# A change to a kernel

A Trainium2 kernel in raw Bass. Each change is traced through the code before it is run; then its result is given, and at the end why.

## The inputs

From the reference program:

~~~python
D_MODEL = 1024
BATCH = 1
SEQ = 256
DEPTH = 2
HEAD_DIM = 64
D_FF = 2816
MACARON_WEIGHT = 0.5
NORM_EPS = 1e-6
QBLK = 128
GATHER_QBLK = 16
NEG_INF = -1e30
FORCE_SCORE = 1e9
REL_BUCKETS = 32
REL_MAX_DIST = 1024
A_SLOT = 0
C_SLOT = 8
D_SLOT = 16
REL_SLOTS = 24
A_HEADS = 8
A_KV_HEADS = 2
A_WINDOW = 128
B_HEADS = 8
MLA_Q_RANK = 256
MLA_KV_RANK = 128
MLA_NOPE = 64
MLA_ROPE = 32
MLA_V = 64
ROPE_THETA = 10000.0
C_HEADS = 8
C_KV_HEADS = 2
CMP_BLOCK = 32
CMP_STRIDE = 16
CMP_HIDDEN = 256
SEL_BLOCK = 64
SEL_TOPK = 8
NSA_WINDOW = 256
D_HEADS = 8
MOBA_BLOCK = 256
MOBA_TOPK = 3
AB_COLS = (A_HEADS * HEAD_DIM, A_KV_HEADS * HEAD_DIM, A_KV_HEADS * HEAD_DIM, MLA_Q_RANK, MLA_KV_RANK, MLA_ROPE)
CD_COLS = (C_HEADS * HEAD_DIM,) + (C_KV_HEADS * HEAD_DIM,) * 6 + (3 * C_HEADS,) + (D_HEADS * HEAD_DIM,) * 3
AB_OUT = A_HEADS * HEAD_DIM + B_HEADS * MLA_V
CD_OUT = C_HEADS * HEAD_DIM + D_HEADS * HEAD_DIM
kernel_name = 'hybrid_swa_mla_nsa_moba_macaron'
def setup_inputs(seed: int = 0) -> dict:
    key = jax.random.key(seed)
    keys = iter(jax.random.split(key, 64))
    def normal(shape, scale):
        return scale * jax.random.normal(next(keys), shape, jnp.float32)
    def dense(fan_in, fan_out):
        return normal((fan_in, fan_out), fan_in ** -0.5)
    def gain(n):
        return 1.0 + normal((n,), 0.05)
    def add_ffn(d, prefix):
        d[prefix + '_pre'] = gain(D_MODEL)
        d[prefix + '_post'] = gain(D_MODEL)
        d[prefix + '_wg'] = dense(D_MODEL, D_FF)
        d[prefix + '_wu'] = dense(D_MODEL, D_FF)
        d[prefix + '_wd'] = dense(D_FF, D_MODEL)
    d = {}
    d['x'] = normal((BATCH, SEQ, D_MODEL), 1.0)
    d['rel_bias_table'] = normal((REL_BUCKETS, REL_SLOTS), 0.3)
    add_ffn(d, 'l0_ffn1')
    d['l0_mix_pre'] = gain(D_MODEL)
    d['l0_mix_post'] = gain(D_MODEL)
    d['l0_w_in'] = dense(D_MODEL, sum(AB_COLS))
    d['l0_sinks'] = normal((A_HEADS,), 0.5)
    d['l0_mla_q_norm'] = gain(MLA_Q_RANK)
    d['l0_mla_w_uq'] = dense(MLA_Q_RANK, B_HEADS * (MLA_NOPE + MLA_ROPE))
    d['l0_mla_kv_norm'] = gain(MLA_KV_RANK)
    d['l0_mla_w_ukv'] = dense(MLA_KV_RANK, B_HEADS * (MLA_NOPE + MLA_V))
    d['l0_w_out'] = dense(AB_OUT, D_MODEL)
    add_ffn(d, 'l0_ffn2')
    add_ffn(d, 'l1_ffn1')
    d['l1_mix_pre'] = gain(D_MODEL)
    d['l1_mix_post'] = gain(D_MODEL)
    d['l1_w_in'] = dense(D_MODEL, sum(CD_COLS))
    d['l1_nsa_pe_k'] = normal((CMP_BLOCK, HEAD_DIM), 0.3)
    d['l1_nsa_pe_v'] = normal((CMP_BLOCK, HEAD_DIM), 0.3)
    d['l1_nsa_wk1'] = dense(CMP_BLOCK * HEAD_DIM, CMP_HIDDEN)
    d['l1_nsa_wk2'] = dense(CMP_HIDDEN, HEAD_DIM)
    d['l1_nsa_wv1'] = dense(CMP_BLOCK * HEAD_DIM, CMP_HIDDEN)
    d['l1_nsa_wv2'] = dense(CMP_HIDDEN, HEAD_DIM)
    d['l1_w_out'] = dense(CD_OUT, D_MODEL)
    add_ffn(d, 'l1_ffn2')
    return d
def setup_inputs(seed=0):
    import zlib
    import numpy as np
    out = dict(_drawn_inputs(seed))
    spreads = {}
    factors = {'l0_sinks': 7.022,
     'l0_ffn2_post': 3.419,
     'l1_ffn1_post': 3.712,
     'l1_nsa_pe_k': 5.097,
     'l1_ffn2_pre': 2.966,
     'l1_ffn2_post': 4.397,
     'l1_mix_post': 3.24}
    for name, (base, spread) in spreads.items():
        noise = np.random.default_rng([zlib.crc32(name.encode()), seed]).standard_normal(out[name].shape)
        drawn = base * np.exp(spread * noise) if base else spread * noise
        out[name] = jnp.asarray(drawn.astype(out[name].dtype))
    for name, factor in factors.items():
        out[name] = (out[name] * factor).astype(out[name].dtype)
    return out
~~~

## The kernel

This version passes the check below. Parts that the changes do not touch are left out, as marked.

~~~python
import math
from contextlib import ExitStack
import numpy as np
import concourse.bass as bass
from concourse import mybir
F32 = mybir.dt.float32
F32R = mybir.dt.float32r
ALU = mybir.AluOpType
ACT = mybir.ActivationFunctionType
AX = mybir.AxisListType.X
P = 128
PART = P // 2
SEQ = 256
TILES = SEQ // P
D = 1024
# ... lines 16 to 20 left out
HEADS = 8
# ... lines 22 to 24 left out
CMP_BLOCK, CMP_STRIDE, CMP_HID = 32, 16, 256
NCMP = (SEQ - CMP_BLOCK) // CMP_STRIDE + 1
CPAD = 16
# ... lines 28 to 37 left out
FC = FB // P
PEEL = 3
MAIN = KD * 512
DOWN = FC * D
# ... lines 42 to 53 left out
def trunk(nc, a, out):
# ... lines 55 to 81 left out
            return True, 2 * n + WITH_MAIN[n].index(i) + 1
        return False, sum(len(sizes) - 2 for sizes in FIRST_PIECES[:n]) + sum(j not in WITH_MAIN[n] for j in range(i)) + 1
    job_counts = [("ka", 1), ("lat", 3), ("qa", 2), ("kvk", 1), ("ks", 1), ("kvv", 1), ("qc", 2),
                  ("kw", 1), ("qd", 2), ("kd", 2)]
    job_base, n = {}, 0
    for name, k in job_counts:
        job_base[name] = n
        n += k
    XT_GROUPS = ((0,), (1, 2), (3, 4), (5, 6, 7))
    TURNS = {name: i for i, name in enumerate(("norm1", "out0", "norm2", "norm3", "norm4", "out1", "norm5"))}
    proj_base = {"w_in0": 0, "w_in1": 2 * len(MIX0_BLOCKS)}
    rstd_base, n = {}, 0
    for name, k in [("pre0", 2), ("post0", 2), ("pre1", 2), ("lat", 4), ("post1", 2), ("pre2", 2), ("post2", 2),
                    ("pre3", 2), ("post3", 2), ("pre4", 2), ("post4", 2), ("pre5", 2), ("post5", 2)]:
        rstd_base[name] = n
        n += k
    n_rstd = n
    ss_of, n = {}, 0
    for name, r in rstd_base.items():
        for i in range(4 if name == "lat" else 2):
            ss_of[r + i] = n
            n += 2 if name.startswith("post") else 1
    n_ss = n
    OUT = {"w_in0": [4, 8, 10], "up": [12, 16], "w_in1": [20, 22, 28, 30, 32, 34]}
    ATT = {"swa": 0, "mla": 1, "slc": 2, "win": 3, "moba": 4}
    UNITS = TILES * HEADS
    LAST_BASE = 2 * UNITS
    LAST_STEPS = ([(("slc", 0, hh), ("win", 0, hh)) for hh in range(HEADS)] + [(("slc", 1, hh),) for hh in range(HEADS)] +
                  [((name, t, hh),) for hh in range(HEADS) for name, t in (("win", 1), ("moba", 0))] +
                  [(("moba", 1, hh),) for hh in range(HEADS)])
    ALL_STEPS = LAST_BASE + len(LAST_STEPS)
    OUT_AT = {("swa", 0): 1, ("swa", 1): 2, ("mla", 0): 3, ("mla", 1): 4, ("cmp", 0): 5, ("cmp", 1): 6, ("slc", 0): 7,
              ("win", 0): 8, ("slc", 1): 9, ("win", 1): 10, ("moba", 0): 11, ("moba", 1): 12}
    HEAD_BANK = {("swa", 0): 6, ("swa", 1): 7, ("mla", 0): 6, ("mla", 1): 7, ("cmp", 0): 6, ("cmp", 1): 7, ("slc", 0): 6,
                 ("win", 0): 7, ("slc", 1): 1, ("win", 1): 7, ("moba", 0): 6, ("moba", 1): 1}
    FREED_BY = {("mla", 0): ("swa", 0), ("mla", 1): ("swa", 1), ("slc", 0): ("cmp", 0), ("win", 0): ("cmp", 1),
                ("win", 1): ("win", 0), ("moba", 0): ("slc", 0), ("moba", 1): ("slc", 1)}
    LAG_T, LAG_V = 3, 5
    AHEAD = {"swa": 4, "slc": 5}
    with ExitStack() as ctx:
        def sb(name, shape, dt=F32):
            return ctx.enter_context(nc.sbuf_tensor(name, shape, dt))
        def sem(name):
            return ctx.enter_context(nc.semaphore(name))
        ps = ctx.enter_context(nc.psum_tensor("ps", [P, 8, 512], F32))
        with nc.sbuf_tensor("lead", [P, 2 * HEADS * SEQ + MAIN], F32) as lead:
            pass
        bias = sb("bias", [P, 2 * HEADS, SEQ])
        raw = sb("raw", [P, 2, MAIN])
        w_hi = sb("w_hi", [P, 2, MAIN], F32R)
        w_lo = sb("w_lo", [P, 2, MAIN], F32R)
        with nc.sbuf_tensor("mix_k", [P, 2 * DOWN], F32R) as mix_k:
            pass
        raw_down = sb("raw_down", [P, DOWN])
        down_hi = sb("down_hi", [P, DOWN], F32R)
        down_lo = sb("down_lo", [P, DOWN], F32R)
        x = sb("x", [P, TILES, D])
        with nc.sbuf_tensor("moba_k", [P, TILES, D], F32R) as moba_k:
            pass
        xn = sb("xn", [P, TILES, D])
        xt_hi = sb("xt_hi", [P, KD, SEQ], F32R)
        xt_lo = sb("xt_lo", [P, KD, SEQ], F32R)
        gpost = sb("gpost", [P, D])
        h = sb("h", [P, TILES, FB])
        ht_hi = sb("ht_hi", [P, FC, SEQ], F32R)
        ht_lo = sb("ht_lo", [P, FC, SEQ], F32R)
        with nc.sbuf_tensor("end_hi", [P, DOWN], F32R) as end_hi, nc.sbuf_tensor("end_lo", [P, DOWN], F32R) as end_lo, \
                nc.sbuf_tensor("end_ht", [P, 2, FC, SEQ], F32R) as end_ht:
            pass
        heads = sb("heads", [P, 2 * DOWN])
        logit = sb("logit", [P, 3, SEQ])
        probt = sb("probt", [P, 3, SEQ])
        ident = sb("ident", [P, P])
        causal = sb("causal", [P, SEQ])
        cmp_off = sb("cmp_off", [P, TILES, CPAD])
        cmp_ok = sb("cmp_ok", [P, TILES, CPAD])
        small = sb("small", [P, S_COLS])
        half = sb("half", [P, 1])
        spare = sb("spare", [P, 1])
        sumsq = sb("sumsq", [P, n_ss])
        meansq = sb("meansq", [P, n_rstd])
        rstd = sb("rstd", [P, n_rstd])
        low = sb("low", [P, len(ATT) * UNITS])
        total = sb("total", [P, len(ATT) * UNITS])
        share = sb("share", [P, len(ATT) * UNITS])
        cmp_low = sb("cmp_low", [P, TILES, HEADS])
        cmp_sum = sb("cmp_sum", [P, TILES, HEADS])
        neg_sinks = sb("neg_sinks", [P, HEADS])
        sink_exp = sb("sink_exp", [P, UNITS])
        gate = sb("gate", [P, TILES, 3 * HEADS])
        hid = sb("hid", [P, 2, 2 * NCMP])
        rows_dram = nc.dram_tensor("bias_rows", [SLOTS, ROW], F32, kind="Internal").ap()
        qk = heads[:, 0:10 * SEQ].rearrange("p (s c) -> p s c", s=10)
        val = heads[:, 10 * SEQ:14 * SEQ].rearrange("p (t c) -> p t c", t=TILES)
        val2 = heads[:, 14 * SEQ:16 * SEQ].rearrange("p (t a c) -> p t a c", t=TILES, a=2)
        raw_end = xn[:, :, :].rearrange("p t c -> p (t c)")
        end_ht_hi, end_ht_lo = end_ht[:, 0, :, :], end_ht[:, 1, :, :]
        gcol = small[:, 0:G_COLS]
        w2v = small[:, S_W2V:S_W2K].rearrange("p (k d) -> p k d", k=2)
        w2k = small[:, S_W2K:S_ROPE].rearrange("p (k a d) -> p k a d", k=2, a=2)
        rope_cs = small[:, S_ROPE:S_SINKS].rearrange("p (t c) -> p t c", t=TILES)
        sinks = small[:, S_SINKS:S_COLS]
        zeros = nc.const_aps.tensor(0.0, (P, P), F32)
        first = lead[:, 2 * HEADS * SEQ + MAIN - KD - KD * (SEQ + 512):]
        first_gain = first[:, 0:KD]
        first_chunks = first[:, KD:].rearrange("p (k c) -> p k c", k=KD)
        first_xt = first_chunks[:, :, 0:SEQ]
        stage = xn
        bias_rows = logit[0:SLOTS, :, :].rearrange("p t c -> p (t c)")[:, 0:ROW]
        attn = raw_down[:, :].rearrange("p (t c) -> p t c", t=TILES)
        latent = val2[:, :, :, :].rearrange("p t a c -> p t (a c)")[:, :, 0:MLA_KV + ROPE]
        stack_q = end_hi[:, :].rearrange("p (s c) -> p s c", s=HEADS)
        stack_k = end_lo[:, 0:4 * SEQ].rearrange("p (low g c) -> p low g c", low=2, g=2)
        mla_qt = bias[:, HEADS:2 * HEADS, :]
        mla_kt = qk
        lat_hi = down_hi[:, 0:3 * SEQ].rearrange("p (k t) -> p k t", k=3)
        lat_lo = down_lo[:, 0:3 * SEQ].rearrange("p (k t) -> p k t", k=3)
        hid_rows = gpost[:, 0:512].rearrange("p (a b j c) -> p a b j c", a=2, b=2, j=4)
        mix_q = end_hi[:, :].rearrange("p (s c) -> p s c", s=HEADS)
        sel_keys = mix_k[:, 0:DOWN].rearrange("p (low c) -> p low c", low=2)[:, :, 512:1024]\
            .rearrange("p low (g c) -> p low g c", g=2)
        win_keys = mix_k[:, DOWN:DOWN + 4 * SEQ].rearrange("p (low g c) -> p low g c", low=2, g=2)
        def both_keys(low_part, g, width):
            sel, win = sel_keys[:, low_part, g, 0:width], win_keys[:, low_part, g, 0:width]
            return bass.AP(tensor=sel.tensor, offset=sel.offset,
                           ap=[list(sel.ap[0]), [win.offset - sel.offset, 2], list(sel.ap[1])])
        moba_q = down_lo[:, :].rearrange("p (s c) -> p s c", s=HEADS)
        def moba_slots(i, par):
            lows = (down_hi[:, 1024 + 512 * par:1536 + 512 * par].rearrange("p (k c) -> p k c", k=2) if i == 0 else
                    (ht_hi, ht_lo)[par][:, :, :])
            return (moba_q[:, 4 * par + 2 * i:4 * par + 2 * i + 2, :],
                    moba_k[:, par, 512 * i:512 * i + 512].rearrange("p (k c) -> p k c", k=2), lows)
        def moba_keys(hh):
            _, hi, lo = moba_slots(hh // 4, hh % 2)
            return hi[:, hh % 4 // 2, :], lo[:, hh % 4 // 2, :]
        kcmp = end_ht[:, 0, 0, 0:4 * CPAD].rearrange("p (g low c) -> p g low c", g=2, low=2)
        kcmp_zero = end_ht[:, 0, 0, 0:4 * CPAD].bitcast(F32)
        hid_cols = probt[:, 0:2, :].rearrange("p a b -> p (a b)").rearrange("p (a b j c) -> p a b j c", a=2, b=2, j=4)
        mla_q = xn[:, :, 0:HEADS * MLA_K].rearrange("p t (h c) -> p t h c", h=HEADS)
        zk = logit[:, :, :].rearrange("p a b -> p (a b)")[:, 0:480].rearrange("p (m g c) -> p m g c", m=16, g=2)
        zv = heads[:, 8 * SEQ:8 * SEQ + 480].rearrange("p (m g c) -> p m g c", m=16, g=2)
        vcmp = h[:, :, :].rearrange("p g (a d) -> p g a d", a=4)
        branches = [flat.rearrange("p (h d) -> p h d", h=HEADS)
                    for flat in (h[:, :, :].rearrange("p t c -> p (t c)"), heads[:, 8 * SEQ:10 * SEQ])]
        hid_weights = bias[:, :, :].rearrange("p s c -> p (s c)").rearrange("p (m c) -> p m c", c=CMP_HID)
        def bias_of_slot(slot, keys):
            first = bias[:, slot, keys - 1:keys]
            return bass.AP(tensor=first.tensor, offset=first.offset, ap=[list(first.ap[0]), [-1, keys]])
        def latent_unit(u):
            return ATT["mla"] * UNITS <= u < (ATT["mla"] + 1) * UNITS
        def parts_of(u):
            if u < LAST_BASE:
                return ((("swa", "mla")[u // UNITS], u % UNITS // HEADS, u % HEADS),)
            return LAST_STEPS[u - LAST_BASE]
        def width_of(u):
            return sum(P * (t + 1) for _, t, _ in parts_of(u))
        def cols_of(u):
            at = 0
            for name, t, hh in parts_of(u):
                yield name, t, hh, slice(at, at + P * (t + 1)), column(name, t, hh)
                at += P * (t + 1)
        def column(name, t, hh):
            return UNITS * ATT[name] + HEADS * t + hh
        def units_by(u):
            return sum(len(parts_of(v)) for v in range(u + 1))
        def last_step(name, t):
            return max(u for u in range(ALL_STEPS) if (name, t, HEADS - 1) in parts_of(u))
        def own_bank(u):
            if u < UNITS * ATT["mla"]:
                return u % 6
            if latent_unit(u):
                return (1, 3, 4, 5, 2, 0)[(u - UNITS * ATT["mla"]) % 6]
            return (4, 5, 2, 0, 3)[(u - LAST_BASE) % 5]
        def score_bank(u):
            return ps[:, own_bank(u), SEQ:2 * SEQ]
# ... lines 257 to 263 stand in the diff
        def copied(u):
            mine = copied_by_act(u)
            return (pt_by_act if mine else pt_copied), sum(copied_by_act(v) == mine for v in range(u + 1))
# ... lines 267 to 273 stand in the diff
        first_hi, first_lo = sem("first_hi"), sem("first_lo")
        gate_landed, gate_hi = sem("gate_landed"), sem("gate_hi")
        small_landed, rows_landed = sem("small_landed"), sem("rows_landed")
        main_landed = [sem("main_landed0"), sem("main_landed1")]
        late_landed = [sem("late_landed0"), sem("late_landed1")]
        down_landed, end_landed = sem("down_landed"), sem("end_landed")
        gpost_landed = sem("gpost_landed")
        rows_stored, first_bias_landed, bias_landed = sem("rows_stored"), sem("first_bias_landed"), sem("bias_landed")
        main_hi, main_lo = sem("main_hi"), sem("main_lo")
        d_hi, d_lo = sem("d_hi"), sem("d_lo")
        end_ready, end_h, end_l = sem("end_ready"), sem("end_h"), sem("end_l")
        const_step, table_loaded = sem("const_step"), sem("table_loaded")
        ss_ready, ms_ready, rstd_ready = sem("ss_ready"), sem("ms_ready"), sem("rstd_ready")
        y_ready = sem("y_ready")
        y_scaled, x_new = sem("y_scaled"), sem("x_new")
        xt_ready, xt_h, xt_done = sem("xt_ready"), sem("xt_h"), sem("xt_done")
        t_ready, t_hi, t_done = sem("t_ready"), sem("t_hi"), sem("t_done")
        gu_ready, silu_done, h_ready = sem("gu_ready"), sem("silu_done"), sem("h_ready")
        ht_ready, ht_h, ht_l = sem("ht_ready"), sem("ht_h"), sem("ht_l")
        down_used = sem("down_used")
        rows_step = sem("rows_step")
        proj_ready, proj_out = sem("proj_ready"), sem("proj_out")
        up_ready, up_q_out, kv_out = sem("up_ready"), sem("up_q_out"), sem("kv_out")
        mla_turned, mla_q_done, mla_q_by_act = sem("mla_turned"), sem("mla_q_done"), sem("mla_q_by_act")
        lat_scaled, rope_turned, rope_out, rope_spread = sem("lat_scaled"), sem("rope_turned"), sem("rope_out"), sem("rope_spread")
        rope_step = sem("rope_step")
        scores_ready, logits_ready, probs_ready = sem("scores_ready"), sem("logits_ready"), sem("probs_ready")
        pt_ready, pt_copied, pt_by_act = sem("pt_ready"), sem("pt_copied"), sem("pt_by_act")
        pv_ready, head_out, share_step = sem("pv_ready"), sem("head_out"), sem("share_step")
        branch_added = sem("branch_added")
        sink_added, sink_done = sem("sink_added"), sem("sink_done")
        hid_landed = sem("hid_landed")
        hid_ready, hid_done, hid_turned = sem("hid_ready"), sem("hid_done"), sem("hid_turned")
        hid_summed, hid_low = sem("hid_summed"), sem("hid_low")
        hid_spread, hid_zero = sem("hid_spread"), sem("hid_zero")
        cmp_kv_ready, cmp_kv_done, vcmp_zero = sem("cmp_kv_ready"), sem("cmp_kv_done"), sem("vcmp_zero")
        cmp_s_ready, cmp_step, cmp_e, cmp_p_ready = sem("cmp_s_ready"), sem("cmp_step"), sem("cmp_e"), sem("cmp_p_ready")
        stack_hi, keys_doubled = sem("stack_hi"), sem("keys_doubled")
        mix_hi, mix_doubled, kcmp_hi = sem("mix_hi"), sem("mix_doubled"), sem("kcmp_hi")
        moba_hi, moba_doubled, moba_zeroed = sem("moba_hi"), sem("moba_doubled"), sem("moba_zeroed")
        neg_sinks_ready = sem("neg_sinks_ready")
        cmp_t_ready, cmp_t_done, cmp_o_ready = sem("cmp_t_ready"), sem("cmp_t_done"), sem("cmp_o_ready")
        gate_exp, gate_done = sem("gate_exp"), sem("gate_done")
        stored = sem("stored")
        block = ctx.enter_context(nc.Block())
        scale_a = -HEAD ** -0.5
        N_CONST = 9
        ROPE_K, ROPE_Q = 6, 18
        def main_view(buf, n, k, width):
            return buf[:, n % 2, k * 512:k * 512 + width]
        def wait_block_used(eng, n, g=lambda c, k: c):
            if n < 0:
                return
            s = next(s for s in reversed(STAGES) if first_block[s] <= n)
            m = n - first_block[s]
            if s in FFNS:
                eng.wait_ge(gu_ready, g(2 * (FFNS.index(s) * FBLOCKS + m + 1), 2))
            elif s == "l0_mix":
# ... lines 332 to 427 left out
        def _(sp):
# ... lines 429 to 443 left out
            def load_constants():
                sp.dma_start(bias_rows, a["bias_rows"]).then_inc(rows_landed, 16)
                sp.dma_start(small[:, :], a["small"]).then_inc(small_landed, 16)
                sp.dma_start(gpost[:, :], bass.AP(tensor=a[f"{STAGES[0]}_post"].tensor, offset=0, ap=[[0, P], [1, D]]))\
# ... lines 448 to 543 left out
        def _(pool):
# ... lines 545 to 550 left out
            step(pool.affine_select(out=ident[:, :], in_=ident[:, :], compare_op=ALU.not_equal, fill=1.0,
                                    base=0, pattern=[[-1, P]], channel_multiplier=1))
# ... lines 553 to 556 left out
            step(pool.affine_select(out=causal[:, P:SEQ], in_=causal[:, P:SEQ], compare_op=ALU.is_ge, fill=BIG,
                                    base=0, pattern=[[-1, P]], channel_multiplier=1))
            for m, fill in ((cmp_off, BIG), (cmp_ok, 0.0)):
                step(pool.affine_select(out=m[:, :, :], in_=m[:, :, :], compare_op=ALU.is_ge, fill=fill,
                                        base=1 - CMP_BLOCK, pattern=[[P, TILES], [-CMP_STRIDE, CPAD]],
# ... lines 562 to 623 left out
            for r in range(n_rstd):
# ... lines 625 to 645 left out
                if r == rstd_base["post4"]:
                    pool.wait_ge(rstd_ready, r)
                    pool.wait_ge(x_new, 4 * 4)
                    pool.memset(gpost[:, 0:512], 0.0).then_inc(hid_zero, 1)
# ... lines 650 to 672 left out
                if r == last_r:
                    pass
# ... lines 675 to 685 left out
        def _(act):
# ... lines 687 to 696 left out
            def load_gpost(s):
                act.dma_start(gpost[:, :], bass.AP(tensor=a[f"{s}_post"].tensor, offset=0, ap=[[0, P], [1, D]]))\
# ... lines 699 to 720 left out
            def turned_hi(name, t, gain=None, groups=range(len(XT_GROUPS))):
                base = TURNS[name]
                for i in groups:
                    group = XT_GROUPS[i]
                    act.wait_ge(xt_ready, 8 * base + 4 * t + i + 1)
# ... lines 726 to 802 left out
                    if u == 0:
                        act.wait_ge(rows_stored, 16)
                    src = ps[:, 6, :].rearrange("p (c t) -> p c t", c=FC)[:, :, t * P:(t + 1) * P]
                    act.activation(end_ht_hi[:, :, t * P:(t + 1) * P], src, ACT.Copy).then_inc((end_h, ht_h)[t], 1)
                def down_rows(jc, part, g):
                    if isinstance(jc, int) and jc == FBLOCKS - 1:
                        act.wait_ge(end_landed, 16 * (u + 1))
                        act.activation(down_part(end_hi, part), down_part(raw_end, part), ACT.Copy).then_inc(d_hi, 1)
                        return
                    if part == 0:
                        act.wait_ge(down_landed, g(16 * (u * (FBLOCKS - 1) + jc + 1), 16))
                    act.activation(down_part(down_hi, part), down_part(raw_down, part), ACT.Copy).then_inc(d_hi, 1)
                def behind(jc, g):
                    turned_h(jc, g)
                    for part in range(2):
                        down_rows(jc, part, g)
                def step(jc, g, which=(0, 1)):
                    if jc >= 1:
                        behind(jc - 1, g)
                    silu(jc, 0, g)
                    if both_first(u, jc):
                        silu(jc, 1, g)
                    split_main(n0 + jc + 1, g, which)
                    if not both_first(u, jc):
                        silu(jc, 1, g)
                def fixed(c, k):
                    return c
                def first_step():
                    silu(0, 0, fixed)
                    silu(0, 1, fixed)
                    split_first(1, 4)
                    split_first(1, 5)
                if u == 0:
                    first_step()
                else:
                    step(0, fixed, which=(1,))
                step(1, fixed)
                with act.Fori(0, (FBLOCKS - PEEL) // 2) as i:
                    for q in range(2):
                        step(2 + q, lambda c, k, i=i: c + (2 * k if k != 32 else 32) * i)
                behind(FBLOCKS - 2, fixed)
                silu(FBLOCKS - 1, 0, fixed)
                for part in range(2):
                    down_rows(FBLOCKS - 1, part, fixed)
                turned_end(0)
                if n0 + FBLOCKS < total_blocks:
                    split_main(n0 + FBLOCKS)
                silu(FBLOCKS - 1, 1, fixed)
                join(s_no, lambda: turned_end(1))
            def project_out(j0, s_no, copies, tiles=range(TILES)):
                for t in tiles:
                    r = rstd_base[f"pre{s_no}"] + t
                    act.wait_ge(rstd_ready, r + 1)
                    act.wait_ge(proj_ready, j0 + t + 1)
                    for dst, src in copies(t):
                        act.activation(dst, src, ACT.Copy, scale=rstd[:, r:r + 1]).then_inc(proj_out, 1)
            def copy(u):
# ... lines 860 to 866 stand in the diff
                    act.wait_ge(logits_ready, units_by(u - 1) + i + 1)
                    act.activation(prob_slot(u)[:, keys], prob_slot(u)[:, keys], ACT.Exp,
                                   bias=low[:, at:at + 1], scale=-1.0, accum_out=total[:, at:at + 1]).then_inc(probs_ready, 1)
            def exps_ahead(name, ns=None):
                for n in ns or range(AHEAD[name]):
                    exp(UNITS * ATT[name] + n)
            def exps(name, count=UNITS, aside={}, copies=0):
                base = UNITS * ATT[name]
                ahead = AHEAD.get(name, 0)
                for u in range(base + copies, base + ahead - 2):
                    if copied_by_act(u):
                        copy(u)
                for u in range(base + ahead, base + count):
                    n = u % UNITS
                    t = n // HEADS
                    exp(u)
                    if u - base in aside:
                        aside[u - base]()
                    if u - base >= 2 and copied_by_act(u - 2):
                        copy(u - 2)
                    if u < UNITS and n % HEADS == HEADS - 1:
                        act.wait_ge(sink_added, t + 1)
                        cols = slice(HEADS * t, HEADS * (t + 1))
                        act.activation(sink_exp[:, cols], sink_exp[:, cols], ACT.Exp).then_inc(sink_done, 1)
            first_norm()
            ffn(0, 0)
            n0 = first_block["l0_mix"]
            j0 = proj_base["w_in0"]
            split_main(n0 + 1, which=(1,))
            project_out(j0, 1, lambda t: [(stage[:, t, 0:256], ps[:, 4 + t, 0:256]),
                                          (latent[:, t, :], ps[:, 4 + t, 256:416])])
            act.wait_ge(proj_out, OUT["w_in0"][0])
            lat, lat_r = ss_of[rstd_base["lat"]], rstd_base["lat"]
            for r, (src, width) in enumerate([(stage[:, 0, 0:256], MLA_Q), (stage[:, 1, 0:256], MLA_Q),
                                              (latent[:, 0, 0:MLA_KV], MLA_KV), (latent[:, 1, 0:MLA_KV], MLA_KV)]):
                act.activation(h[:, r % 2, 0:width], src, ACT.Square, accum_out=sumsq[:, lat + r:lat + r + 1])\
                   .then_inc(ss_ready, 1)
                if r == 1:
                    act.wait_ge(ss_ready, lat + 2)
            split_main(n0 + 2)
            project_out(j0 + 2, 1, lambda t: [(stage[:, t, 640:768], ps[:, 2 + t, 0:P]),
                                              (stage[:, t, 768:1024], ps[:, 2 + t, P:3 * P])])
            split_main(n0 + 3)
            for t in range(TILES):
                act.wait_ge(rstd_ready, lat_r + 3 + t)
                kv_latent = latent[:, t, 0:MLA_KV]
                act.activation(kv_latent, kv_latent, ACT.Copy, scale=rstd[:, lat_r + 2 + t:lat_r + 3 + t]).then_inc(lat_scaled, 1)
            act.wait_ge(t_ready, job_base["ka"] + 1)
            for g in range(2):
                rows = slice(64 * g, 64 * g + 64)
                act.activation(stack_k[rows, 0, g, :], t_bank(job_base["ka"])[rows, :], ACT.Copy).then_inc(stack_hi, 1)
            for k in range(3):
                job = job_base["lat"] + k
                act.wait_ge(t_ready, job + 1)
                act.activation(lat_hi[:, k, :], t_bank(job), ACT.Copy, scale=gcol[:, G_Q + k:G_Q + k + 1])\
                   .then_inc(t_hi, 1)
            def queries_hi(t):
# ... lines 924 to 954 left out
            exps("mla", aside={8: lambda: latent_values(1)})
            turned_hi("out0", 0)
            act.wait_ge(pv_ready, 2 * UNITS)
# ... lines 958 to 1027 left out
            copy(LAST_BASE)
            project_out(j0 + 10, 4, lambda t: [(val[:, t, :], ps[:, 2 - t, :])], tiles=(1,))
            exps("slc", ALL_STEPS - LAST_BASE, copies=1)
            turned_hi("out1", 0)
            act.wait_ge(pv_ready, ALL_STEPS)
# ... lines 1033 to 1037 left out
        def _(pe):
# ... lines 1039 to 1214 left out
            def attention(parts, base, count, turned=None, aside={}):
                def scores(u):
                    names = [name for name, _, _ in parts_of(u)]
                    name, t, hh = parts_of(u)[0]
                    if latent_unit(u) and (u - base) % 2 == 0 and u - base < HEADS:
                        pe.wait_ge(*((mla_q_done, 1), (mla_q_done, 2), (mla_q_by_act, 1), (mla_q_done, 3))[(u - base) // 2])
                        if u == base:
                            pe.wait_ge(kv_out, 2)
                            pe.wait_ge(rope_spread, 1)
                    if u == UNITS * ATT["mla"] + 3:
                        pe.wait_ge(proj_out, OUT["up"][0] + 2)
                    if u == UNITS * ATT["mla"] + 4:
                        pe.wait_ge(proj_out, OUT["up"][0] + 3)
                    _, q_of, k_of, _ = parts[name]
                    depth = 6 if u < LAST_BASE else 5
                    if u - base >= depth:
# ... lines 1231 to 1237 left out
                    if u == LAST_BASE + 2:
                        pe.wait_ge(proj_out, OUT["w_in1"][5] - 1)
                    if u == LAST_BASE + 3:
                        pe.wait_ge(cmp_t_done, 1)
                    if u == LAST_BASE + 4:
                        pe.wait_ge(t_done, job_base["qd"] + 1)
                    if u == LAST_BASE:
# ... lines 1245 to 1264 left out
                def values(u):
                    pe.wait_ge(*copied(u))
                    for name, t, hh, cols, _ in cols_of(u):
                        if hh == 0 and (name, t) in FREED_BY:
                            pe.wait_ge(head_out, OUT_AT[FREED_BY[name, t]])
                        if (name, t, hh) == ("mla", 0, 0):
                            pe.wait_ge(mla_q_done, 3)
                        if (name, t, hh) == ("mla", 1, 0):
# ... lines 1273 to 1283 left out
                    ins.then_inc(pv_ready, 1)
                ahead = AHEAD.get(parts_of(base)[0][0], 0)
                def first_scores(ns=range(ahead)):
                    for n in ns:
                        scores(base + n)
                def first_turns():
                    for n in range(LAG_T, ahead):
                        turn_probs(base + n - LAG_T)
                def run():
                    if by_pairs(base):
# ... lines 1294 to 1298 left out
                def pair(n):
                    turned_ahead = max(ahead - LAG_T, 0)
                    for v in (n - 1, n):
                        if ahead <= v < count:
                            scores(base + v)
                    for v in (n - 4, n - 3):
                        if turned_ahead <= v < count:
                            turn_probs(base + v)
                    if turned and n == count + LAG_V:
                        turn_first_rows()
                    for v in (n - 7, n - 6):
                        if 0 <= v < count:
                            values(base + v)
# ... lines 1312 to 1314 left out
                def turn_first_rows():
                    pe.wait_ge(logits_ready, units_by(base + count - 1))
                    for v in range(base + count - (6 if base < LAST_BASE else 5), base + count - 3):
                        pe.wait_ge(*copied(v))
                    pe.wait_ge(head_out, OUT_AT[parts_of(base + count - 1)[0][0], 0])
# ... lines 1320 to 1322 left out
                def step(n):
                    if n < count:
                        scores(base + n)
                    if n in aside:
                        aside[n]()
                    if LAG_T <= n < count + LAG_T:
                        turn_probs(base + n - LAG_T)
                    if turned and n == count + LAG_T - 1:
                        turn_first_rows()
                    if n >= LAG_V and (n - LAG_V) % 2 == 1:
                        values(base + n - LAG_V - 1)
                        values(base + n - LAG_V)
# ... lines 1335 to 1368 left out
            first_swa, turn_first_swa, run_swa = attention({"swa": ("swa", lambda hh: stack_q[:, hh, :], lambda hh: (stack_k[:, 0, hh // 4, :], stack_k[:, 1, hh // 4, :]),
                                                    lambda kt, hh: stage[:, kt, 896 + HEAD * (hh // 4):896 + HEAD * (hh // 4) + HEAD])},
                                           0, UNITS, aside={UNITS + 1: lambda: turn_rope_keys()})
# ... lines 1372 to 1397 left out
            for u in range(UNITS - 3, UNITS):
                pe.wait_ge(*copied(u))
            pe.wait_ge(logits_ready, UNITS)
# ... lines 1401 to 1433 left out
            _, _, run_mla = attention({"mla": ("mla", lambda hh: mla_qt[0:MLA_K, hh, :], lambda hh: (mla_kt[0:MLA_K, hh, :],),
                                            lambda kt, hh: val[:, kt, hh * HEAD:(hh + 1) * HEAD])}, UNITS, UNITS,
                                   turned="out0", aside=mla_aside)
            run_mla()
            w_out("out0", n0 + 4, 1, OUT_AT["mla", 1])
# ... lines 1439 to 1510 left out
            def compressed_values(t):
                pe.wait_ge(t_done, job_base["kd"] + t + 1)
                pe.wait_ge(cmp_t_done, 1)
                for g in range(2):
                    ins = mm(ps[:, 6 + t, g * 256:(g + 1) * 256], probt[:, t, g * P:(g + 1) * P],
                             vcmp[:, g, :, :].rearrange("p a d -> p (a d)"), True, True)
                ins.then_inc(cmp_o_ready, 1)
            first_last, turn_first_probs, run_last = attention({
# ... lines 1519 to 1524 left out
                LAST_BASE, ALL_STEPS - LAST_BASE, turned="out1")
# ... lines 1526 to 1534 left out
        def _(dve):
# ... lines 1536 to 1569 left out
            def y_scale(s_no, t, parts=range(2)):
# ... lines 1571 to 1574 left out
                for part in parts:
                    cols = slice(part * 512, part * 512 + 512)
                    dve.wait_ge(ss_ready, ss_of[r + t] + part + 1)
                    dve.scalar_tensor_tensor(xn[:, t, cols], ps[:, 2 * t + part, :], weight, gpost[:, cols],
# ... lines 1579 to 1643 left out
                                      ALU.subtract).then_inc(d_lo, 1)
                def behind(jc, g):
                    turned_h(jc, g)
                    for part in range(2):
                        down_rows(jc, part, g)
                def step(jc, g, which=(0, 1)):
                    if jc >= 1:
                        behind(jc - 1, g)
                    mul(jc, 0, g)
                    if both_first(u, jc):
                        mul(jc, 1, g)
                    split_main(n0 + jc + 1, g(2 * (n0 + jc + 1) + 1, 2), which)
                    if not both_first(u, jc):
                        mul(jc, 1, g)
                    turn_h(jc, g)
                def fixed(c, k):
                    return c
                def first_step():
                    mul(0, 0, fixed)
                    mul(0, 1, fixed)
                    split_first(1, 4)
                    split_first(1, 5)
                if u == 0:
                    first_step()
                else:
                    step(0, fixed, which=(1,))
                step(1, fixed)
                with dve.Fori(0, (FBLOCKS - PEEL) // 2) as i:
                    for q in range(2):
                        step(2 + q, lambda c, k, i=i: c + 2 * k * i)
                behind(FBLOCKS - 2, fixed)
                mul(FBLOCKS - 1, 0, fixed)
                for part in range(2):
                    down_rows(FBLOCKS - 1, part, fixed)
                turned_end(0)
                if n0 + FBLOCKS < total_blocks:
                    split_main(n0 + FBLOCKS)
                mul(FBLOCKS - 1, 1, fixed)
                join(s_no, lambda: turned_end(1))
            def link(ins):
                shares[0] += 1
                ins.then_inc(share_step, 1)
                dve.wait_ge(share_step, shares[0])
            def attention(parts, base, count, sums, outputs, turned=None, aside={}):
                def logits(u):
                    dve.wait_ge(scores_ready, u + 1)
                    if u >= 6:
                        dve.wait_ge(pt_ready, u - 5)
                    for name, _, hh, keys, at in cols_of(u):
                        first = neg_sinks[:, hh:hh + 1] if name == "swa" else 3.0e38
                        dve.tensor_tensor_reduce(prob_slot(u)[:, keys], score_bank(u)[:, keys],
                                                 parts[name](hh, keys.stop - keys.start), 1.0, first, ALU.add, ALU.min,
                                                 low[:, at:at + 1]).then_inc(logits_ready, 1)
                    if u < UNITS and u % HEADS == HEADS - 1:
                        dve.wait_ge(logits_ready, u + 1)
                        cols = slice(u + 1 - HEADS, u + 1)
                        dve.tensor_tensor(sink_exp[:, cols], low[:, cols], sinks[:, :], ALU.add).then_inc(sink_added, 1)
                def copy(u):
# ... lines 1702 to 1708 stand in the diff
                    for n in ns:
                        logits(base + n)
                def first_copies():
                    for n in range(LAG_T, ahead):
                        if not copied_by_act(base + n - LAG_T):
                            copy(base + n - LAG_T)
                def run():
                    for n in range(ahead, count + LAG_V + 1):
                        step(n)
                def turned_copy(n):
# ... lines 1719 to 1729 stand in the diff
                        turned_lo(turned, 0)
                    if n - LAG_V in outputs:
                        outputs[n - LAG_V]()
                return first_logits, first_copies, run
            def head_bank(name, t):
                return ps[:, HEAD_BANK[name, t], :].rearrange("p (h d) -> p h d", h=HEADS)
            def columns(name, t):
                return slice(column(name, t, 0), column(name, t, HEADS))
            def shares_of(name, t, extra=False, gate_no=None):
                cols = columns(name, t)
                dve.wait_ge(probs_ready, units_by(last_step(name, t)))
                source = total[:, cols]
                if extra:
                    dve.wait_ge(sink_done, t + 1)
                    link(dve.tensor_tensor(share[:, cols], source, sink_exp[:, HEADS * t:HEADS * (t + 1)], ALU.add))
                    source = share[:, cols]
                link(dve.reciprocal(share[:, cols], source))
                if gate_no is not None:
                    link(dve.tensor_tensor(share[:, cols], share[:, cols],
                                           gate[:, t, HEADS * gate_no:HEADS * (gate_no + 1)], ALU.mult))
            def shares_of_both(t):
                dve.wait_ge(probs_ready, units_by(last_step("win", t)))
                both = slice(column("slc", 0, 0), column("moba", 0, 0))
                shares_at, totals_at = (buf[:, both].rearrange("p (b t h) -> p t b h", b=2, t=TILES)[:, t, :, :]
                                        for buf in (share, total))
                link(dve.reciprocal(shares_at, totals_at))
                link(dve.tensor_tensor(shares_at, shares_at, gate[:, t, HEADS:3 * HEADS].rearrange("p (b h) -> p b h", b=2),
                                       ALU.mult))
            def shares_of_next():
                dve.wait_ge(probs_ready, units_by(last_step("moba", 0)))
                both, gated = slice(column("win", 1, 0), column("moba", 0, HEADS)), columns("win", 1)
                link(dve.reciprocal(share[:, both], total[:, both]))
                link(dve.tensor_tensor(share[:, gated], share[:, gated], gate[:, 1, 2 * HEADS:3 * HEADS], ALU.mult))
            def scale(name, t, col):
                dve.wait_ge(pv_ready, last_step(name, t) + 1)
                dst = attn[:, t, col:col + 512].rearrange("p (h d) -> p h d", h=HEADS)
                dve.tensor_tensor(dst, head_bank(name, t), spread(share[:, columns(name, t)], [P, HEADS, HEAD]),
                                  ALU.mult).then_inc(head_out, 1)
            def scale_branch(i, name, t):
                dve.wait_ge(pv_ready, last_step(name, t) + 1)
                if i >= 2:
                    dve.wait_ge(branch_added, i - 1)
                dve.tensor_tensor(branches[i % 2], head_bank(name, t), spread(share[:, columns(name, t)], [P, HEADS, HEAD]),
                                  ALU.mult).then_inc(head_out, 1)
            for i in range(len(FIRST_PIECES[0])):
                for k in range(first_start(0, i), first_start(0, i) + FIRST_PIECES[0][i]):
                    if k < BY_DVE:
                        dve.wait_ge(gate_landed if k == 0 else first_landed[0][k], 16)
                        dve.tensor_scalar(xt_hi[:, k, :], first_xt[:, k, :], first_gain[:, k:k + 1], None, ALU.mult)\
                           .then_inc(first_x_dve, 1)
                    x_is_high(dve, k)
                    dve.scalar_tensor_tensor(xt_lo[:, k, :], first_xt[:, k, :], first_gain[:, k:k + 1],
                                             xt_hi[:, k, :].bitcast(F32), ALU.mult, ALU.subtract).then_inc(first_x_lo, 1)
                if i == 0:
                    dve.wait_ge(gate_hi, 1)
                split_first(0, i)
            for i in range(4):
                split_first(1, i)
# ... lines 1788 to 1824 left out
            first_swa, _, run_swa = attention({"swa": lambda hh, keys: bias_of_slot(hh, keys)}, 0, UNITS,
                                           {8: lambda: shares_of("swa", 0, extra=True), 16: lambda: shares_of("swa", 1, extra=True)},
                                           {8: lambda: scale("swa", 0, 0), 16: lambda: scale("swa", 1, 0)},
                                           aside={UNITS + 3: lambda: rope_keys()})
# ... lines 1829 to 1844 left out
            _, _, run_mla = attention({"mla": lambda hh, keys: causal[:, SEQ - keys:SEQ]}, UNITS, UNITS,
                                   {8: lambda: shares_of("mla", 0), 16: lambda: shares_of("mla", 1)},
                                   {8: lambda: scale("mla", 0, 512), 16: lambda: scale("mla", 1, 512)},
# ... lines 1848 to 1967 left out
            dve.tensor_copy(probt[:, 0:2, :], ps[:, 0, :].rearrange("p (t c) -> p t c", t=TILES)).then_inc(cmp_t_done, 1)
# ... lines 1969 to 1974 left out
            first_last, copy_first_probs, run_last = attention(
                {"slc": lambda hh, keys: bias_of_slot(hh, keys), "win": lambda hh, keys: bias_of_slot(hh, keys),
                 "moba": lambda hh, keys: bias_of_slot(HEADS + hh, keys)}, LAST_BASE, ALL_STEPS - LAST_BASE,
# ... lines 1978 to 2041 left out
~~~

## The check

Each version is built for the chip and then run in the instruction-level simulator with its race detector on. The run must end, and the outputs must be finite and agree with the reference within bounds. A version can fail by a data race, a semaphore race, a deadlock, NaN or inf, wrong values, a read of memory that it has not written, or a refusal by the build. The simulator fills memory that was never written with NaN and refuses most reads of bytes that still belong to an earlier tile.

## Change 1, to the kernel above

~~~diff
--- before.py
+++ after.py
@@ -257,7 +257,7 @@
         def turned_bank(u):
             return ps[:, own_bank(u), 0:SEQ]
         def by_pairs(base):
-            return base != UNITS * ATT["mla"]
+            return base == LAST_BASE
         def copied_by_act(u):
             by_turns = LAST_BASE + 2 * HEADS <= u < LAST_BASE + 4 * HEADS
             return u // UNITS != ATT["mla"] and u % HEADS in ((0, 3, 6) if by_turns else (0, 2))
@@ -267,7 +267,12 @@
         def prob_slot(u):
             return logit[:, u % 6, :] if u % 6 < 3 else gpost[:, (u % 6 - 3) * SEQ:(u % 6 - 2) * SEQ]
         def probt_slot(u):
-            return probt[:, u % 4, :] if u % 4 < 3 else gpost[:, 3 * SEQ:4 * SEQ]
+            if u >= LAST_BASE and u % 6 >= 4:
+                return heads[:, (u % 6 - 4) * SEQ:(u % 6 - 3) * SEQ]
+            slot = u % 6 if u >= LAST_BASE else u % 4
+            return probt[:, slot, :] if slot < 3 else gpost[:, 3 * SEQ:4 * SEQ]
+        def slot_read(u):
+            return u - 3 if u < LAST_BASE else max(u - 5, LAST_BASE)
         x_landed = [sem(f"x_landed{t}") for t in range(TILES)]
         first_x_hi, first_x_lo, first_x_dve = sem("first_x_hi"), sem("first_x_lo"), sem("first_x_dve")
         first_landed = [[sem(f"first_landed{n}_{i}") for i in range(len(m))] for n, m in enumerate(FIRST_PIECES)]
@@ -860,7 +865,7 @@
                 keys = width_of(u)
                 act.wait_ge(pt_ready, u + 1)
                 if u >= 4:
-                    act.wait_ge(pv_ready, u - 3)
+                    act.wait_ge(pv_ready, slot_read(u))
                 act.activation(probt_slot(u)[:, 0:keys], turned_bank(u)[:, 0:keys], ACT.Copy).then_inc(pt_by_act, 1)
             def exp(u):
                 for i, (_, _, _, keys, at) in enumerate(cols_of(u)):
@@ -1702,7 +1707,7 @@
                     keys = width_of(u)
                     dve.wait_ge(pt_ready, u + 1)
                     if u >= 4:
-                        dve.wait_ge(pv_ready, u - 3)
+                        dve.wait_ge(pv_ready, slot_read(u))
                     dve.tensor_copy(probt_slot(u)[:, 0:keys], turned_bank(u)[:, 0:keys]).then_inc(pt_copied, 1)
                 ahead = AHEAD.get(parts_of(base)[0][0], 0)
                 def first_logits(ns=range(ahead)):
@@ -1719,11 +1724,15 @@
                     if LAG_T <= n < count + LAG_T and not copied_by_act(base + n - LAG_T):
                         copy(base + n - LAG_T)
                 def step(n):
+                    copy_first = by_pairs(base) and n % 2 == 1
+                    if copy_first:
+                        turned_copy(n)
                     if n < count:
                         logits(base + n)
                     if n in aside:
                         aside[n]()
-                    turned_copy(n)
+                    if not copy_first:
+                        turned_copy(n)
                     if n - LAG_T + 1 in sums:
                         sums[n - LAG_T + 1]()
                     if turned and n == count + LAG_T:
~~~

### Trace

1. The diff, hunk by hunk.
   - `by_pairs`: true only for `LAST_BASE`. The swa attention (base 0) loses its paired order on PE, and mla is unchanged.
   - `probt_slot`: from `LAST_BASE` on, six slots by `u % 6`. Slots 0 to 2 are in `probt`, 3 is `gpost[:, 768:1024]`, 4 is `heads[:, 0:256]`, 5 is `heads[:, 256:512]`.
   - `slot_read(u)`: the pv_ready count to wait for.
   - ACT `copy` and DVE `copy`: `pv_ready` waits use `slot_read(u)`.
   - DVE `step`: for the last attention, odd n runs `turned_copy(n)` before `logits`.

2. Numbers. UNITS = 2·8 = 16 and LAST_BASE = 32. LAST_STEPS has 8 + 8 + 16 + 8 = 40 entries, so ALL_STEPS = 72. Units 32..39 are slc/win at t=0, heads 0..7; 40..47 are slc at t=1, heads 0..7. Unit 48 is win t=1 head 0, and unit 50 is win t=1 head 1.

3. Does swa without pairs stall? PE `step(n)` does scores(n), turn(n-3), and at even n ≥ 6 values(n-6), values(n-5). At n=6 these are values 0 and 1; at n=10, values 4 and 5; at n=20, values 14 and 15. DVE copies n-3 after logits(n).
   - DVE n=12: copy(9) waits `pv_ready` 6, given at PE n=10. That needs copied(5), done at DVE n=8.
   - ACT copy(8) waits `pv_ready` 5, also from PE n=10, whose scores come before turn(8) at n=11.
   - logits(10) waits `pt_ready` 5, which is turn(4) at PE n=7.

   Every wait points to earlier work. The swa aside at UNITS+1 = 17 lies inside the trips that must reach n=20. The body of `run` is partly left out; nothing printed stalls.

4. Slot reuse counts. Unit u takes the slot of u-6, and `slot_read(u)` is u-5, meaning units up to u-6 have been read. u=38 waits 33, so unit 32 (slot 2) is finished. u=71 (slot 5) waits 66, so unit 65 is finished. For u=32..37 the wait is 32, so all mla reads of the old four slots are over. The last attention's own reuse closes with `max(u - 5, LAST_BASE)`.

5. `probt[:, 0:2, :]` also holds the compressed probabilities that `compressed_values` reads. Formerly units 32 and 33 wrote slots 0 and 1; now 36 and 37 do. The first writes there move later, so this grows safer. Slot 2 is written at 32 rather than 34, and gpost 768:1024 at 33 rather than 35. `hid_rows` stops at column 512 and `prob_slot` at 768, so neither overlaps that last quarter.

6. DVE with copy first. n=7: copy(36) needs `pt_ready` 37. PE turns 35 and 36 in pair(7) (n-4, n-3) after scores(38) and scores(39). Scores(39) reuses the bank of 34, whose copy is ACT's (34 % 8 = 2), and logits(36) was issued by DVE earlier. At n=9, copy(38) needs turn(38), which follows scores(40), scores(41); those reuse banks of 35 and 36, copied by DVE at n=6 and n=7. No cycle appears. The exact lines of the depth wait are left out.

7. What lives in `heads[:, 0:512]`? The allocation matters. `end_hi`, `end_lo` and `end_ht` are opened in a `with` whose body is `pass`, then `heads = sb("heads", [P, 2 * DOWN])` follows. The closed scope gives its space back, so `heads` starts where `end_hi` starts, the same device by which `lead` covers `bias` and the first half of `raw`. DOWN = FC·D. `end_hi` viewed as `(s c)` with s=HEADS supplies queries of SEQ columns, so DOWN = 8·256 = 2048, and FC = 2. Then `end_hi` is heads columns 0:2048, `end_lo` is 2048:4096, and `end_ht` starts at `logit`.

8. The printed layout agrees: `branches[1]` is heads 2048:2560, `val` 2560:3584 and `val2` 3584:4096. All stay clear of columns 0:2048, where `mix_q = end_hi[:, :].rearrange("p (s c) -> p s c", s=HEADS)` lies. So `mix_q[:, 0, :]` is `heads[:, 0:256]`, and `mix_q[:, 1, :]` is `heads[:, 256:512]`: exactly new slots 4 and 5.

9. Is `mix_q` still needed? It is the eight-head query stack of the second mixer. `both_keys` joins `sel_keys` and `win_keys` so that one query head serves slc and win. `moba_q` in `down_lo` serves only moba. The last attention's q_of lines are left out, but the printed query views leave `mix_q` as the only fit: `stack_q` is the same bytes, and `mla_qt` lies in the bias slots that `bias_of_slot(HEADS + hh, keys)` reads for moba.

10. Run by hand. Unit 34 (34 % 6 = 4) is slc/win t=0, head 2, width 256. ACT copy(34) waits `pt_ready` 35 and `pv_ready` 32, then writes 256 columns over head 0's queries. Unit 32's scores had used them already, but unit 40 (slc t=1, head 0) reads head 0 again and finds transposed probabilities. Unit 35 (slot 5, DVE) overwrites head 1 before unit 41. Units 48 and 50 (win t=1, heads 0 and 1) are hurt likewise. Nothing rewrites the queries.

11. Might this be a race first? Unit 32's score matmul precedes turn(34) on PE, and MATMULs complete in program order, as the Trainium skill's "TensorE: Matmul & The Clock Gate" page states; copy(34) waits on that turn. Scores(40) follows scores(39), which reuses bank 4 of unit 34 after its copy. Scores(41) reuses the bank of 36, copied by DVE after 35. Before unit 48, copy(46) overwrites slot 4 only after turn(46), which pair order places behind scores(48) (pair(16) does scores 47, 48 and turns 44, 45). The accesses look ordered, so the wrong bytes are read cleanly, subject to the left-out depth wait.

12. Could it be NaN? The copied values are exponentials shifted by the row minimum of the negated logits, hence finite and at most about 1; all 256 columns are written at 34 and 35. Later writes to the slots also carry finite values. Scores remain finite, and the exp is again normalised by `low`.

13. Operand rules. The copies go PSUM to SBUF in F32 on ACT and DVE, both legal. A builder check on F32 bytes later read through an F32R name is not visible, so no refusal follows from printed lines.

14. Weighing. Swa order, slot counts and the swapped DVE order hold. The new slots 4 and 5 lie on query heads 0 and 1 of the second mixer, destroyed at units 34 and 35 and needed again from unit 40, on every schedule. Tile 1 rows get wrong slc and win attention for two heads, and the output is expected to be finite but wrong. A race report is the second possibility, should a left-out wait be weaker than assumed.

Verdict before the run: it gives wrong values (chance of passing: 5 in 100).

### Result

The version read memory that it had not written, or went out of bounds.

~~~text
RuntimeError: Attempt to read data for sbuf tensor end_hi (id: 24) accessed memory that's potentially conflicting with
  - heads (line 123, 
~~~

## Trying a fix

Step 10 found this fault. The message's `end_hi` is the storage of `mix_q`, and the conflicting `heads` (its line 123; the rest is cut) holds new slots 4 and 5. A repair needs 512 columns whose last reader is past; `causal` and the compression weights likely supply them.

~~~diff
--- before.py
+++ after.py
@@ -269,5 +269,5 @@
         def probt_slot(u):
             if u >= LAST_BASE and u % 6 >= 4:
-                return heads[:, (u % 6 - 4) * SEQ:(u % 6 - 3) * SEQ]
+                return causal[:, :] if u % 6 == 4 else small[:, S_W2V:S_W2V + SEQ]
             slot = u % 6 if u >= LAST_BASE else u % 4
             return probt[:, slot, :] if slot < 3 else gpost[:, 3 * SEQ:4 * SEQ]
~~~

Slots 4 and 5 leave the queries, while six slots, `slot_read` and both orders remain. `causal` is last read by mla in the printed lines. `w2v` and `w2k` should span 384 columns at 64 per head, so 256 fit, and their matmuls likely precede unit 34. Neither adds storage. A left-out later reader, or a stall in the changed order that the first fault hid, remains the risk. Chance of passing: 75 in 100.

The patched version passed the check.

The pass confirms that slots 4 and 5 off the query bytes remove the refusal, and that both new places hold in the simulator; the patched version was not run on a chip. The patch cures the fault, keeps all six slots and adds no wait. It gives up `causal` and 256 columns of `small` for later use. The width of `causal` is printed; the width of the `small` part and the last readers of both places were partly guessed, since lines are left out. No hunk was run alone.

## Why change 1 failed

The rule comes from the message and the stated check: most reads under one name are refused when their bytes were last written under another. Before the change every slot lay in `probt` or `gpost`, and no copy of probabilities wrote through `heads`. The refused read is likely unit 40's score matmul; the line that gives the last attention its queries is left out.

A chip would be harmed (not run): by the code, the queries are really overwritten, and it would compute scores from probabilities.

The trace in hindsight. Steps 7 to 10 found the right bytes and reader. Step 11 went wrong in its conclusion: "so the wrong bytes are read cleanly". It assumed that an ordered read of overwritten bytes only yields bad values. The write goes through `heads` and the read through `end_hi`, and the check as stated "refuses most reads of bytes that still belong to an earlier tile". Step 13 came near with "F32 bytes later read through an F32R name", but asked only about a refusal by the build. Step 14 then expected finite wrong values, ranked a race second and never weighed a refused read.

Step 11 also has two false numbers. Unit 34 uses bank 2, since `(4, 5, 2, 0, 3)[(u - LAST_BASE) % 5]` at index 2 gives 2; unit 39 has the same bank, so the reuse itself holds. There is also no `pair(16)`: the test `n == count + LAG_V` needs n = 45 and `pair` takes two units at a time, so n is odd. `pair(17)` does scores 48 and 49 and then turns 45 and 46. The order claimed, turn(46) behind scores(48), still holds.

To carry over. When a buffer is moved onto bytes that two tensor names share, list every later read under the other name; if a live one follows the new write, expect this simulator, which refuses most such reads, to refuse that read before any output is compared.
